# A change to a kernel

A Trainium2 kernel in raw Bass. Each change is traced through the code before it is run; then its result is given, and at the end why.

## The inputs

From the reference program:

~~~python
D_MODEL = 1024
BATCH = 1
SEQ = 256
DEPTH = 1
HEAD_DIM = 64
SB_HEADS = 8
MB_HEADS = 8
SB_WIDTH = SB_HEADS * HEAD_DIM
MB_WIDTH = MB_HEADS * HEAD_DIM
SB_QBLOCK = 128
MB_BLOCK = 256
MB_TOPK = 3
MB_QCHUNK = 64
REL_BUCKETS = 32
REL_MAX_DIST = 128
IN_WIDTH = 3 * SB_WIDTH + 3 * MB_WIDTH + 2 * D_MODEL
N_EXPERTS = 64
N_GROUPS = 8
TOPK_GROUPS = 4
TOPK_EXPERTS = 8
EXPERT_FF = 256
SHARED_FF = 256
ROUTED_SCALE = 2.5
MOE_ROW_BLOCK = 256
N_MOD = 6
EPS = 1e-6
NEG = -1e30
D_CONV = D_MODEL
CONV_WIDTH = 3
MLA_HEADS = 8
QK_NOPE = 128
QK_ROPE = 64
V_HEAD = 128
Q_LORA = 256
KV_LORA = 128
ROPE_THETA = 10000.0
Q_BLOCK = 128
MEM_LEN = 256
MEM_HEADS = 4
MEM_HEAD_DIM = D_MODEL // MEM_HEADS
N_EXPERTS_2 = 16
EXPERT_FF_2 = 1024
CAPACITY_FACTOR = 2
IN_COLS = 3 * D_CONV + Q_LORA + KV_LORA + QK_ROPE + 2 * D_MODEL
_drawn_inputs = setup_inputs
def setup_inputs(seed=0):
    out = dict(first_inputs(seed))
    for name, value in second_inputs(seed + 1).items():
        if name != "x":
            out[name + "_2"] = value
    return out
def setup_inputs(seed=0):
    import zlib
    import numpy as np
    out = dict(_drawn_inputs(seed))
    spreads = {}
    factors = {'norm_mix_g_2': 2.917,
     'conv_b_2': 4.249,
     'q_norm_g_2': 8.0,
     'kv_norm_g_2': 8.0,
     'b_gate_2': 8.0,
     'norm_mem_g_2': 8.0,
     'norm_memkv_g_2': 8.0,
     'norm_moe_g_2': 10.209,
     'norm_final_g_2': 8.031}
    for name, (base, spread) in spreads.items():
        noise = np.random.default_rng([zlib.crc32(name.encode()), seed]).standard_normal(out[name].shape)
        drawn = base * np.exp(spread * noise) if base else spread * noise
        out[name] = __import__('jax').numpy.asarray(drawn.astype(out[name].dtype))
    for name, factor in factors.items():
        out[name] = (out[name] * factor).astype(out[name].dtype)
    return out
~~~

## The kernel

This version passes the check below. Parts that the changes do not touch are left out, as marked.

~~~python
import math
from contextlib import ExitStack
import numpy as np
import concourse.bass as bass
from concourse import mybir
F32 = mybir.dt.float32
F32R = mybir.dt.float32r
I32 = mybir.dt.int32
ALU = mybir.AluOpType
ACT = mybir.ActivationFunctionType
AX = mybir.AxisListType.X
P = 128
D = 1024
KT = D // P
T = 256
# ... lines 16 to 18 left out
HEADS = 8
PAIRS = HEADS // 2
HD = 64
E1, FF1 = 64, 256
# ... lines 23 to 25 left out
PLANNED = 68
EXTRA = T * TOPK // 32
ITEMS = PLANNED + EXTRA + 4
ROUNDS1 = MIDDLE // 4
PASSES1 = 6 + 3 * ROUNDS1
# ... lines 31 to 37 stand in the diff
DMAS = [_n for _g in GATES + [4] for _n in [4] * _g + [2] * (_g // 2)]
FULL, WIDE, QUAD = ((0, 64), (1, 64)), ((0, 96), (1, 32)), ((0, 32), (1, 32), (2, 32), (3, 32))
E2, FF2, CAP2 = 16, 1024, 32
# ... lines 41 to 44 left out
RING, SLOT = 6, 4096
# ... lines 46 to 65 left out
    before = (r[:, None] < r[None, :]).astype(np.float32)
# ... lines 67 to 75 left out
    half = MLA_ROPE // 2
# ... lines 77 to 107 left out
ADA_FIRST, ADA = 4, 12
ADA_BEHIND = {2: (4,), 3: (5, 6), 4: (7, 8), 5: (9,)}
ADA_ORDER = (0, 2, 1, 3) + tuple(range(ADA_FIRST, ADA))
IN_A = {}
CHUNKS_A = [("w_ada", 512 * ADA_ORDER[_j], 512, 8) for _j in range(ADA_FIRST)]
for _c in range(10):
    IN_A[_c] = len(CHUNKS_A)
# ... lines 115 to 126 stand in the diff
        at.append(m)
        m += 1 if c[0] in WHOLE else 2
    return at, m
SLOT_A, NA = slots_of(CHUNKS_A, 0)
# ... lines 131 to 133 left out
SPLIT = [("a", n) for n, c in enumerate(CHUNKS_A) if c[0] not in WHOLE] + \
        [("b", n) for n, c in enumerate(CHUNKS_B) if c[0] not in WHOLE]
SPLIT_AT = {x: k for k, x in enumerate(SPLIT)}
JOBS = ["rel"]
JOBS += ["ms1", "sum1"] + [f"ada{_j}" for _j in range(ADA_FIRST)]
for _c in range(6):
    JOBS += [f"in{_c}_{_j}" for _j in range(2)] + {3: ["ms0"], 4: ["sum0"]}.get(_c, []) + [f"ada{_j}" for _j in ADA_BEHIND.get(_c, ())]
for _p in range(PAIRS):
# ... lines 142 to 148 stand in the diff
JOBS += ["fill0"]
for _p in range(HEADS // 2):
    _a, _b, _f = 2 * _p, 2 * _p + 1, 4 * _p
    JOBS += [f"ls{_a}", f"ls{_b}"] + [f"fill{_f + _n}" for _n in ((0, 1) if _p else (1, 2))]
    JOBS += [f"lp{_a}"] + ([f"fill{_f + 2}"] if _p else []) + [f"lp{_b}"] + ([] if _p else [f"fill{_f + 3}"]) + [f"lo{_a}"]
    JOBS += ([f"fill{_f + 3}"] if _p else []) + [f"lo{_b}"]
JOBS += [f"conv{j}" for j in range(4)] + [f"mla{j}" for j in range(4)] + ["mix0", "mix1", "mix2", "mix3"]
JOBS += ["mq0", "ms5", "mq1", "row5", "mq2", "mS0", "mS1", "mq3", "mP0", "mP1", "mS2", "mS3", "mO0", "mO1"]
JOBS += ["mP2", "mo0", "mP3", "mO2", "mo1", "mO3", "mo2", "mo3"]
# ... lines 158 to 164 stand in the diff
for _name in JOBS + JOBS2:
    if _name in PLACED:
        AT[_name] = (PLACED[_name], sum(b == PLACED[_name] for b, _ in AT.values()))
# ... lines 168 to 172 left out
assert len(AT) == len(JOBS) + len(JOBS2)
def last_uses(names):
    return list({AT[n][0]: n for n in names}.values())
def build(nc, a, out):
    ctx = ExitStack()
    with ctx:
        def sb(name, shape, dt=F32):
            return ctx.enter_context(nc.sbuf_tensor(name, shape, dt))
        def sem(name):
            return ctx.enter_context(nc.semaphore(name))
        ring_place = nc.sbuf_base
        sb("ring_place", [P, RING * SLOT + 8])
        ring_place += -ring_place % 32
        ring = nc.alloc_sbuf_tensor_at("ring", [P, RING, SLOT], F32, offset=ring_place)
        ring_r = nc.alloc_sbuf_tensor_at("ring_r", [P, RING, SLOT], F32R, offset=ring_place)
# ... lines 188 to 199 left out
        psum = ctx.enter_context(nc.psum_tensor("psum", [P, 8, 512], F32))
        bias_table = nc.dram_tensor("bias_table", (HEADS, PAD), F32, kind="Internal").ap()
        def buf(i, n=BUF, off=0):
            return arena[:, i * BUF + off:i * BUF + off + n]
# ... lines 204 to 208 left out
        before = cst[:, C_BEFORE:C_BEFORE + P]
        after = cst[:, C_AFTER:C_AFTER + P]
# ... lines 211 to 213 left out
        xT, hT = tiles(0), tiles(1)
        QK = tiles(2, 16)
        V1 = buf(4).rearrange("p (t f) -> p t f", t=TT)
        G1 = tiles(5, 16)
        merged = tiles(8)
# ... lines 219 to 225 stand in the diff
        late_rows = [buf(9, 512, 0), buf(9, 512, 512)]
        onehot = buf(6, T, 768)
        bias_st = buf(2, PAD)[0:HEADS, :]
# ... lines 229 to 264 left out
        shg_s, sha = (buf(10, 512, o).rearrange("p (k t) -> p k t", t=T) for o in (0, 512))
# ... lines 266 to 303 left out
        WHOLE_X = {"h1": hT, "merged": merged, "h4": hT, "conv": gbT, "mla": oT, "yn": yn, "h5": hT}
# ... lines 305 to 313 left out
        mem_normed, mem_moved = sem("memory_normed"), sem("memory_moved")
# ... lines 315 to 319 left out
        load_a = [sem(f"ring_slot{i}_loaded_a") for i in range(RING)]
        load_b = [sem(f"ring_slot{i}_loaded_b") for i in range(RING)]
        load_x = [sem(f"added_slot{i}_loaded") for i in range(RING2 - RING)]
# ... lines 323 to 342 left out
        table_ready = sem("item_table_ready")
        hn_high = sem("h_rows_high_ready")
# ... lines 345 to 350 stand in the diff
        act_squares = sem("squares_by_scalar_ready")
        u5_ready, u6_ready = (sem(n) for n in ("memory_input_gained", "second_moe_input_gained"))
# ... lines 353 to 364 left out
        def full(eng, name):
            eng.wait_ge(bank_full[AT[name][0]], AT[name][1] + 1)
            return bank(name)
        def evacuated(eng, name):
            eng.wait_ge(bank_free[AT[name][0]], AT[name][1] + 1)
        def frees(ins, name):
            ins.then_inc(bank_free[AT[name][0]], 1)
        def where(chunk_id):
            part, n = chunk_id
            chunks, at, base, loads = (CHUNKS_A, SLOT_A, 0, load_a) if part == "a" else (CHUNKS_B, SLOT_B, NA, load_b)
# ... lines 375 to 381 stand in the diff
        parted = (buf(8), buf(1))
        ONCE, PARTED = RING2, RING2 + 1
        def slot2(c, first):
# ... lines 385 to 393 left out
            s = (NA + NB + j) % RING
            return ring[:, s, :], load_b[s], sum(pieces(CHUNKS_B[m]) for m in range(len(CHUNKS_B)) if SLOT_B[m] % RING == s)
# ... lines 396 to 400 left out
        def split_views(k, q):
            s = where(SPLIT[k])[0]
            c = slice(q * SLOT // 4, (q + 1) * SLOT // 4)
            return ring[:, s, c], ring_r[:, s, c], ring_r[:, (s + 1) % RING, c]
        @block.sync
        def _(sp):
            def load(ap, spec, done):
                name, c0, cols, k = spec
                if spec[:3] == ("w_in_2", 3072, 512):
                    dst = ap.rearrange("p (k c) -> p k c", k=k)
# ... lines 411 to 420 stand in the diff
                        sp.dma_start(dst[:, 4 * h:4 * h + 4, :], a[name][0, 512 * h:512 * h + 512, 0:cols].rearrange("(k p) c -> p k c", p=P))\
                          .then_inc(landed, 16)
                else:
                    sp.dma_start(ap[:, 0:k * cols].rearrange("p (k c) -> p k c", k=k),
                                 a[name][0, :, c0:c0 + cols].rearrange("(k p) c -> p k c", p=P)).then_inc(done, 16)
            sp.dma_start(vec[:, :], a["vectors"]).then_inc(vec_in, 16)
            sp.dma_start(xT, a["x_columns"].rearrange("p (k t) -> p k t", t=T)).then_inc(x_in, 16)
            for n, spec in enumerate(CHUNKS_A):
                if SLOT_A[n] >= RING:
                    sp.wait_ge(used_a, SLOT_A[n] - RING + 1)
# ... lines 431 to 442 stand in the diff
            def reuse(m):
                if REUSED.get(m) == PIECES // 2:
                    sp.wait_ge(kv_made, PIECES)
                    sp.dma_start(down_sh, a["w_down_sh"][0].rearrange("(k p) c -> p k c", p=P)).then_inc(down_sh_in, 16)
                elif m in REUSED:
# ... lines 448 to 454 stand in the diff
                reuse(m)
                c = m % RING
                done = load_a[(NA + c) % RING]
                released(m, i)
                dst = ring[:, (NA + c) % RING, :].rearrange("p (e g k) -> p e g k", e=2, g=2)
                for j, e in enumerate((e0, e1)):
                    for g, w in enumerate(("w_gate_e", "w_up_e")):
                        src = a[w][0, e].rearrange("(p k) f -> p (k f)", p=P)
                        sp.dma_start(dst[:, j, g], src[:, k * FF1:(k + KT // 2) * FF1]).then_inc(done, 16)
            def down(m, e0, e1, i=0):
                reuse(m)
                c = m % RING
                done = load_a[(NA + c) % RING]
                released(m, i)
                dst = ring[:, (NA + c) % RING, :].rearrange("p (e k) -> p e k", e=2)
                for j, e in enumerate((e0, e1)):
                    sp.dma_start(dst[:, j], a["w_down_e"][0, e].rearrange("(p k) f -> p (k f)", p=P)).then_inc(done, 16)
# ... lines 472 to 478 left out
                down(m + 4, e[0], e[1], i)
                down(m + 5, e[2], e[3], i)
# ... lines 481 to 492 stand in the diff
                pair(21 + i * 12, es[2:4])
                quad(24 + i * 12, es[4:8])
            extra = sp.value_load(tab_i[0:1, PLANNED + EXTRA:PLANNED + EXTRA + 1], min_val=0, max_val=EXTRA // 4)
            turns = sp.snap(extra + 1)
            with sp.Fori(0, turns) as i:
                quad(STEADY, experts(i * 4 + (PLANNED - 4), 4), i * 6)
            for n, spec in enumerate(CHUNKS_B):
                m = SLOT_B[n] - NA
                if m < RING:
                    sp.wait_ge(used_a, turns * 6 + (NU + STEADY + m - RING + 1))
                else:
                    sp.wait_ge(used_b, m - RING + 1)
                load(ring[:, SLOT_B[n] % RING, :], spec, load_b[SLOT_B[n] % RING])
            def expert2(c, i, first):
                place, landed, _ = slot2(c, first)
                if c < 16:
                    dst = gate_and_up(c, first)
                    for g, w in enumerate(("w_exp_gate_2", "w_exp_up_2")):
                        src = a[w][0, i * 4 + (c // 4 + 4 * (not first))].rearrange("(p k) f -> p (k f)", p=P)
                        sp.dma_start(dst[g], src[:, (c % 4) * 2 * FF2:((c % 4) + 1) * 2 * FF2]).then_inc(landed, 16)
                else:
                    dst = place.rearrange("p (e f) -> p e f", e=4)
                    for j in range(4):
                        sp.dma_start(dst[:, j], a["w_exp_down_2"][0, i * 4 + (j + 4 * (not first)), (c - 16) * P:(c - 15) * P, :])\
                          .then_inc(landed, 16)
            for c in range(24):
                if c == ONCE:
                    full(sp, "mla3")
                elif c == PARTED:
                    full(sp, "gN3")
                elif c > PARTED:
                    sp.wait_ge(used_b, NB + c - RING2 - 1 + 2 * (c > 2 * RING2 + 1))
                elif ORDER2[c] in ("first added", "second added"):
                    full(sp, "mO3")
                else:
                    sp.wait_ge(used_b, NB + ORDER2[c] - RING + 1)
                expert2(c, 0, True)
            with sp.Fori(0, TURNS2 - 1) as i:
                for c in range(24):
                    sp.wait_ge(used_b, i * 24 + (NB + 24 + c - RING2 + 1))
                    expert2(c, i, False)
            for j in range(4):
                t, half = j // 2, slice(512 * (j % 2), 512 * (j % 2) + 512)
                evacuated(sp, f"oN{j}")
                sp.dma_start(out[0, t * P:(t + 1) * P, half], oN[:, t, half]).then_inc(out_done, 16)
            sp.wait_ge(out_done, 64)
# ... lines 539 to 541 left out
        def arrived_moe1(eng, m, i=None):
            s = (NA + m) % RING
            base = sum(pieces(CHUNKS_A[n]) for n in range(len(CHUNKS_A)) if SLOT_A[n] % RING == s)
            count = 16 * (base + sum(DMAS[m % RING:m + 1:RING]))
# ... lines 546 to 555 left out
        def _(pool):
# ... lines 557 to 568 left out
            full(pool, f"av{PAIRS - 1}")
# ... lines 570 to 576 left out
        def _(act):
            A = nc.scalar.activation
            def copy_out(name, dst, src=None):
                src = full(act, name) if src is None else src
                frees(A(dst, src, ACT.Copy), name)
            turns_a = [None]
            def high(k, quarters=range(4)):
                if k >= len(SPLIT):
                    return
                for q in quarters:
                    if k == 0 and q == 0:
                        act.wait_ge(first_in, 16)
                    if q == (2 if k == 0 else 0):
                        arrived(act, SPLIT[k])
                        part, n = SPLIT[k]
                        m = (SLOT_A if part == "a" else SLOT_B)[n] + 1
                        if part == "a":
                            if m >= RING:
                                act.wait_ge(used_a, m - RING + 1)
                        elif m - NA < RING:
                            act.wait_ge(used_a, turns_a[0] * 6 + (STEADY + m - RING + 1 + NU - NA))
                        else:
                            act.wait_ge(used_b, m - NA - RING + 1)
                    whole, _, hi = split_views(k, q)
                    A(hi, whole, ACT.Copy).then_inc(w_high, 1)
            def x_high_part(name, half):
                for q in (4 * half, 4 * half + 2):
                    k = slice(q, q + 2)
                    A(PARTS[name][0][:, k, :], WHOLE_X[name][:, k, :], ACT.Copy).then_inc(x_high, 1)
# ... lines 606 to 649 left out
            for p in range(PAIRS + 1):
                if p < PAIRS:
# ... lines 652 to 660 left out
                if p < PAIRS:
# ... lines 662 to 671 left out
                if p == PAIRS:
                    high(11, (0, 1))
                if p:
                    ps = full(act, f"av{p - 1}").rearrange("p (b t) -> p b t", b=2)
                    A(o_hi[:, p - 1::4, :], ps, ACT.Copy).then_inc(x_high, 1)
                if p < PAIRS:
                    high(7 + p, (0, 1))
                    if p:
                        full(act, f"av{p - 1}")
# ... lines 681 to 696 left out
            for k in range(KT):
                if k % 4 == 0:
                    act.wait_ge(normed, 2 + k // 4 + 1)
                A(hT[:, k, :], hT[:, k, :], ACT.Identity, bias=mod[:, 24 + k:25 + k]).then_inc(act_func, 1)
# ... lines 701 to 704 left out
            for j in range(4):
# ... lines 706 to 709 left out
                dst = hN_hi[:, t, :].rearrange("p (k c) -> p c k", k=KT)[:, 64 * half:64 * half + 64, :]
                A(dst, full(act, nm).rearrange("p (c k) -> p c k", k=KT), ACT.Copy).then_inc(hn_high, 1)
            frees(A(shg_s, full(act, "shg").rearrange("p (k t) -> p k t", t=T), ACT.Silu), "shg")
            copy_out("tabT", rT[0:64, :], full(act, "tabT")[0:64, :])
            for q in range(4):
                act.wait_ge(gathered, q + 1)
                A(xg1[:, 2 * q:2 * q + 2, 0:T], psum[:, 4 + 3 * (q % 2), :].rearrange("p (k c) -> p k c", k=2), ACT.Copy).then_inc(g_copied, 1)
            def moe1_pass(p, m, gu, j, i3=0, i12=0, late=0):
                d = 2 if gu == 4 else 1
                act.wait_ge(used_a, i12 + (NU + m + gu))
                A(gu_s, psum[:, 5, :], ACT.Copy).then_inc(gu_copied, 1)
                act.wait_ge(turned, i3 + (p + 1))
# ... lines 722 to 727 stand in the diff
                    if u >= PIECES // 2:
                        c0 = 512 * (u // 2 - 2)
                        A(memV[:, u % 2, c0:c0 + 512], psum[:, 5, :], ACT.Copy).then_inc(kv_copied, 1)
                    else:
                        A(memK[:, 2 * u:2 * u + 2, :], psum[:, 5, :].rearrange("p (k t) -> p k t", t=T), ACT.Copy).then_inc(kv_copied, 1)
                act.wait_ge(pT_copied, i3 + (p + 1))
                act.wait_ge(y0_done, i3 + (p + 1))
                A(y_hi[:, 0:512], psum[:, 4, :], ACT.Copy, scale=wslot[:, j:j + 1]).then_inc(y_high0, 1)
                act.wait_ge(used_a, i12 + (NU + m + gu + d))
# ... lines 737 to 746 stand in the diff
                moe1_pass(8, 24, 4, 2, i * 3, i * 12)
            act.wait_ge(table_ready, 1)
# ... lines 749 to 751 left out
            with act.Fori(0, turns1) as i:
                moe1_pass(PASSES1, STEADY, 4, 2, i, i * 6, late=1)
            kb = SPLIT_AT[("b", 0)]
            high(kb, (0, 1))
            def squares_of_x(j, done, dst=sq[1]):
                A(dst[:, 2 * j:2 * j + 2, :], xT[:, 2 * j:2 * j + 2, :], ACT.Square).then_inc(done, 1)
            def high_pair(name, j):
                A(PARTS[name][0][:, 2 * j:2 * j + 2, :], hT[:, 2 * j:2 * j + 2, :], ACT.Copy).then_inc(x_high, 1)
            for j in range(4):
                act.wait_ge(acc_read, j + 1)
                for k in (2 * j, 2 * j + 1):
                    ins = A(PARTS["h4"][0][:, k, :], xT[:, k, :], ACT.Copy, scale=g_both[:, k:k + 1])
# ... lines 764 to 855 left out
            def memory_high(h):
                A(mo_hi[:, 2 * h:2 * h + 2, :], full(act, f"mO{h}").rearrange("p (k t) -> p k t", t=T), ACT.Copy).then_inc(x_high, 1)
# ... lines 858 to 880 left out
            for j in range(4):
                nm = f"gN{j}"
                t, half = j // 2, j % 2
                dst = hN[:, t, :].rearrange("p (k c) -> p c k", k=KT)[:, 64 * half:64 * half + 64, :]
                frees(A(dst, full(act, nm).rearrange("p (c k) -> p c k", k=KT), ACT.Copy, scale=row_rstd[:, t:t + 1]), nm)
            act.sem_inc(y20_copied, 1)
            with act.Fori(0, TURNS2) as i:
                for e in range(4):
                    act.wait_ge(used_b, i * 24 + (NB + 4 * e + 4))
                    A(gu2_s, psum[:, 5 + 2 * (e % 2), :], ACT.Copy).then_inc(gu2_copied, 1)
# ... lines 891 to 896 left out
                A(y_s[:, 0:512], psum[:, 5, :], ACT.Copy).then_inc(y20_copied, 1)
            for j in range(4):
                act.wait_ge(acc_read, 5 + j)
                A(sq[1][:, 2 * j:2 * j + 2, :], xT[:, 2 * j:2 * j + 2, :], ACT.Square).then_inc(act_squares, 1)
                if j < 2:
                    for k in (2 * j, 2 * j + 1):
                        ins = A(hT[:, k, :], xT[:, k, :], ACT.Copy, scale=vcol("norm_final_g_2", k))
# ... lines 904 to 907 left out
            for j in (1, 3):
                frees(A(oN[:, j // 2, 512:D], full(act, f"oN{j}"), ACT.Copy, scale=rstd_col[:, j // 2:j // 2 + 1]), f"oN{j}")
        @block.vector
        def _(dve):
# ... lines 912 to 987 left out
            for c in range(6):
                if c == 5:
# ... lines 990 to 992 left out
                    ins.then_inc(mem_normed, 1)
# ... lines 994 to 1059 left out
            dve.wait_ge(mod_full, ADA - 2)
# ... lines 1061 to 1114 left out
            frees(V.tensor_copy(lg, ps[:, 0:P]), "route1")
            evacuated(dve, "route1")
# ... lines 1117 to 1170 left out
            frees(V.tensor_tensor(mod[:, 40:48], full(dve, "gate2")[:, 0:8], vcols("b_ada")[:, 40:48], ALU.add), "gate2")
            ps = full(dve, "rank1")
            frees(V.scalar_tensor_tensor(rk, ps[:, 0:P], FAR, sel, ALU.add, ALU.mult), "rank1")
            evacuated(dve, "rank1")
# ... lines 1175 to 1178 left out
            def item_part(w, nm):
                ps = full(dve, nm)[:, 0:TT * (PLANNED + EXTRA)].rearrange("p (t s) -> p t s", t=TT)
                dst = items[:, w, :, 0:PLANNED + EXTRA]
                frees(V.tensor_scalar(dst, ps, -FAR, None, ALU.add) if w == 0 else V.tensor_copy(dst, ps), nm)
# ... lines 1183 to 1215 left out
            ps = full(dve, "count1")
            V.tensor_copy(cnt, ps[E, 0:1])
            frees(V.tensor_copy(keyr, ps[E, E1:2 * E1]), "count1")
            evacuated(dve, "count1")
# ... lines 1220 to 1260 left out
            item_part(0, "itemR")
            item_part(1, "itemW")
            ps = full(dve, "eidx")
# ... lines 1264 to 1267 left out
            frees(V.tensor_copy(rt[0:1, 1990:1991], ps[0:1, PLANNED + EXTRA:PLANNED + EXTRA + 1]), "eidx")
            evacuated(dve, "eidx")
# ... lines 1270 to 1275 left out
            def gather_copy(n, width, c0, count):
                dve.wait_ge(gathered, count)
                b = psum[:, 4 + 3 * (n % 2), :]
                if width == T:
                    dst, src = xg1[:, 2 * n:2 * n + 2, c0:c0 + T], b.rearrange("p (k c) -> p k c", k=2)
                else:
                    dst, src = xg1[:, n, c0:c0 + width], b[:, 0:width]
                V.tensor_copy(dst, src).then_inc(g_copied, 1)
# ... lines 1284 to 1287 left out
            def moe1_pass(p, j, i3=0, copies=None, turn=None):
                if copies:
                    n, width, c0, count = copies
                    for q in range(2):
# ... lines 1292 to 1297 stand in the diff
                dve.wait_ge(y_high0, i3 + (p + 1))
                V.scalar_tensor_tensor(y_lo[:, 0:512], psum[:, 4, :], wslot[:, j:j + 1], y_hi32[:, 0:512], ALU.mult, ALU.subtract)
                if turn is not None:
                    transposed_copy(turn, i3 + (p + 2))
                dve.wait_ge(y_high1, i3 + (p + 1))
                V.scalar_tensor_tensor(y_lo[:, 512:D], psum[:, 7, :], wslot[:, j:j + 1], y_hi32[:, 512:D], ALU.mult, ALU.subtract)\
                 .then_inc(y_copied, 1)
            transposed_copy(0, 1)
# ... lines 1306 to 1314 stand in the diff
            onehots([(8, WIDE, 0), (10, WIDE, P)])
            moe1_pass(2, 0, turn=1)
# ... lines 1317 to 1339 left out
            with dve.Fori(0, turns1) as i:
                slot_weights(i * 4 + (PLANNED - 4), QUAD, 2)
                onehots([(i * 4 + (PLANNED - 4), QUAD, 2 * P)])
                transposed_copy(2, i + (PASSES1 + 1))
                for q in range(4):
                    gather_copy(q, T, P, i * 4 + (12 + KT * ROUNDS1 + q + 1))
                moe1_pass(PASSES1, 2, i)
# ... lines 1347 to 1360 left out
            def gained_pair(src, gain, j, done):
                for k in (2 * j, 2 * j + 1):
                    ins = V.tensor_scalar(hT[:, k, :], src[:, k, :], gain(k), None, ALU.mult)
# ... lines 1364 to 1398 left out
            def scaled_out(name, dst, by):
                ps = full(dve, name).rearrange("p (k t) -> p k t", t=T)
                frees(V.tensor_tensor(dst, ps, by.unsqueeze(1).to_broadcast([P, 2, T]), ALU.mult), name)
# ... lines 1402 to 1465 left out
            def fill_out(n):
                if n < 4:
                    scaled_out(f"fill{n}", gbT[:, 2 * n:2 * n + 2, :], rr)
                elif n >= 8:
# ... lines 1470 to 1652 left out
        def _(pe):
# ... lines 1654 to 1656 left out
            def start(name):
                opened.append(name)
                b, use = AT[name]
                if use:
                    pe.wait_ge(bank_free[b], use)
                return bank(name)
            def done(ins, name):
                ins.then_inc(bank_full[AT[name][0]], 1)
# ... lines 1665 to 1773 left out
            n0 = IN_A[9] - 9
# ... lines 1775 to 1791 left out
            for c in range(6):
# ... lines 1793 to 1795 left out
                for j in range(2):
# ... lines 1797 to 1799 left out
                    elif c:
# ... lines 1801 to 1815 left out
            def attend(p):
                ps = start(f"av{p}")
                pe.wait_ge(sb_a, p + 1)
                evacuated(pe, f"pT{p}")
                for b, pr in ((0, sc_a), (1, sc_pT)):
                    o = b * T
                    for t in range(TT):
                        for i in range(2):
                            v = V1[:, t, b * 512 + (2 * p + i) * HD:b * 512 + (2 * p + i + 1) * HD]
                            src, dst = (pr[:, i, 0:T], (o, o + T)) if t == 0 else (pr[:, i, T:W3], (o + P, o + T))
                            ins = mm(ps[64 * i:64 * i + 64, dst[0]:dst[1]], v, src, start=(t == 0), stop=(t == 1), skip_group_check=True)
                done(ins, f"av{p}")
            halves = (slice(0, 64), slice(64, 128))
            for p in range(PAIRS):
                start(f"zz{p}")
                q, k = [QK[r, p, :] for r in halves], [QK[r, 4 + p, :] for r in halves]
# ... lines 1832 to 1837 left out
                q, k = [QK[r, 8 + p, :] for r in halves], [QK[r, 12 + p, :] for r in halves]
# ... lines 1839 to 1845 left out
                if p == 1:
                    columns(ADA - 3).then_inc(mod_full, 1)
# ... lines 1848 to 1869 left out
            def branch(name, w, k0, m, ks, arriving=None):
                hi, lo = (part[:, k0:k0 + 4, :] for part in PARTS["O"])
                ps = start(name) if ks[0] == 0 else bank(name)
                for t in range(2):
                    c = slice((m + t) * P, (m + t + 1) * P)
                    for k in ks:
                        if t == 0 and arriving is not None:
                            pe.wait_ge(w_low, 4 * arriving + k + 1)
                        evacuated(pe, f"av{k}")
# ... lines 1879 to 1883 left out
            ws = chunk("a", n0 + 10, whole=False)
            branch("brs_0", ws, 0, 0, range(3), SPLIT_AT[("a", n0 + 10)])
            attend(PAIRS - 1)
            branch("brs_1", ws, 0, 2, range(3))
            wm = chunk("a", n0 + 11, whole=False)
            evacuated(pe, f"skip{PAIRS - 1}")
            branch("brm_0", wm, 4, 0, range(3), SPLIT_AT[("a", n0 + 11)])
            branch("brs_0", ws, 0, 0, (3,), SPLIT_AT[("a", n0 + 10)])
            branch("brm_0", wm, 4, 0, (3,), SPLIT_AT[("a", n0 + 11)])
            branch("brs_1", ws, 0, 2, (3,))
            branch("brm_1", wm, 4, 2, range(4))
            evacuated(pe, f"pT{PAIRS - 1}")
# ... lines 1896 to 1900 left out
            for j in range(4):
                if j % 2 == 0:
                    w = chunk("a", n0 + 12 + j // 2, whole=False)
                project(f"out{j}", w, ("merged", 0), 2 * (j % 2), None if j % 2 else SPLIT_AT[("a", n0 + 12 + j // 2)])
# ... lines 1905 to 1910 left out
            modulation(ADA - 2, n0 + 14)
            modulation(ADA - 1, n0 + 15)
            pe.wait_ge(wr1_in, 16)
            ps = start("logit1")
            for k in range(KT):
                pe.wait_ge(act_func, k + 1)
                r = E1 * (k % 2)
                ins = mm(ps[r:r + E1, 0:T], wr1[:, k, :], hT[:, k, :], start=(k < 2), stop=(k >= KT - 2))
# ... lines 1919 to 1925 left out
            def whole_piece(ps, w, src, piece):
                t, half = piece // 2, piece % 2
                for k in range(4 * half, 4 * half + 4):
                    ins = mm(ps[:, t * T:(t + 1) * T], w[:, k, t * P:(t + 1) * P], src[:, k, :], start=(k == 0), stop=(k == KT - 1))
                return ins
            def rows_of_h(prefix, after_first):
                for j in range(4):
                    ps = start(f"{prefix}{j}")
                    t, half = j // 2, j % 2
                    for k in range(4):
                        ins = turn(ps[:, k * P:(k + 1) * P], hT[:, 4 * half + k, t * P:(t + 1) * P], ident)
# ... lines 1937 to 1939 left out
            rows_of_h("hN", lambda: logits("route1", "logit1", E1, C_SUM1))
            gate2 = start("gate2")
# ... lines 1942 to 1951 stand in the diff
            mm(ps[:, 0:E1], before, sel[:, 0:E1], start=True, stop=True)
            mm(ps[:, E1:2 * E1], ones, sel[:, 0:E1], start=True, stop=False)
            done(mm(ps[:, E1:2 * E1], before, sel[:, E1:2 * E1], start=False, stop=True), "rank1")
            ps = start("count1")
            mm(ps[0:64, 0:1], sel[:, 0:E1], ones[:, 0:1], start=True, stop=False)
# ... lines 1957 to 1965 stand in the diff
            for i, src in enumerate((rk, wts)):
# ... lines 1967 to 1975 stand in the diff
                NI = PLANNED + EXTRA
                OH, CH = rt[0:64, 1700:1700 + NI], rt[0:64, 1440 + 3 * E1:1440 + 4 * E1]
                ps = start("itemR")
# ... lines 1979 to 1981 left out
                done(ins, "itemR")
                ps = start("itemW")
                for t in range(TT):
                    ins = mm(ps[:, t * NI:(t + 1) * NI], rT[0:64, T + t * P:T + (t + 1) * P], OH, start=True, stop=True)
                done(ins, "itemW")
                ps = start("eidx")
                mm(ps[0:1, 0:NI], cst[0:64, C_PIDX:C_PIDX + 1], OH, start=True, stop=True)
                done(mm(ps[0:1, NI:NI + 1], rt[0:64, 1417:1418], ones[0:64, 0:1], start=True, stop=True), "eidx")
# ... lines 1990 to 1993 left out
            for nm in ("hN0", "hN1", "hN2", "hN3", "gate2"):
# ... lines 1995 to 2015 left out
            def memory_piece(u):
                c, j = u // 2, u % 2
                if u == 0:
                    pe.wait_ge(mem_moved, 1)
                if j == 0:
                    pe.wait_ge(kv_in, 32 * (c + 1))
                for t in range(2 if c < 2 else 1):
                    for k in range(KT):
                        w = kv_w[c][k // 4][:, k % 4, :]
                        if c >= 2:
                            ins = mm(psum[:, 5, :], memM[:, k, j * P:(j + 1) * P], w, start=(k == 0), stop=(k == KT - 1))
                        else:
                            ins = mm(psum[:, 5, t * T:(t + 1) * T], w[:, (2 * j + t) * P:(2 * j + t + 1) * P], memM[:, k, :],
                                     start=(k == 0), stop=(k == KT - 1))
                ins.then_inc(kv_made, 1)
            def shared_down():
                pe.wait_ge(down_sh_in, 16)
                for m in range(KT):
                    for k in range(2):
                        mm(acc(m), down_sh[:, k, m * P:(m + 1) * P], sha[:, k, :], start=False, stop=False, skip_group_check=True)
            def moe1_pass(p, m, j, kind, prev, i3=0, turn_i=None, copied=None, nxt=None, turned_next=None, late=0):
                gu, d = (2, 1) if len(kind) == 2 else (4, 2)
                held = lambda s: ring[:, (NA + m + s) % RING, :].rearrange("p (e g k f) -> p e g k f", e=2, g=2, f=FF1)
                gate = lambda e, k: held(e // 2 + gu // 2 * (k // 4))[:, e % 2, :, k % 4, :]
                dn = [ring[:, (NA + m + gu + e // 2) % RING, :].rearrange("p (e k f) -> p e k f", e=2, k=2)[:, e % 2]
                      for e in range(gu)]
                width = 64 if kind is FULL else 32
                blocks = [e for e, n in kind for _ in range(n // width)]
                for s in range(gu // 2):
# ... lines 2045 to 2050 stand in the diff
                    if k == KT // 2:
                        for s in range(gu // 2, gu):
                            arrived_moe1(pe, m + s, turn_i)
# ... lines 2054 to 2063 left out
                if prev is not None:
                    pe.wait_ge(y_copied, i3 + p)
                def gu_turns():
                    pe.wait_ge(gu_copied, i3 + (p + 1))
                    pe.wait_ge(pT_copied, i3 + (p + 1))
# ... lines 2069 to 2092 left out
                        gather1(q, w, c0)
                    for r in rest:
                        scatter1(prev, *r, opens=(p == 1))
# ... lines 2096 to 2101 stand in the diff
                for e in range(d):
                    arrived_moe1(pe, m + gu + e, turn_i)
                for half in range(2):
# ... lines 2105 to 2115 left out
                if turned_next is not None:
                    onehot_turn(turned_next, i3 + (p + 2))
# ... lines 2118 to 2144 left out
            with pe.Fori(0, turns1) as i:
                last = 12 + KT * ROUNDS1
                pe.wait_ge(y_copied, i + PASSES1)
                scatter1(2, 0, KT)
                onehot_turn(2, i + (PASSES1 + 1))
# ... lines 2150 to 2155 left out
                moe1_pass(PASSES1, STEADY, 2, QUAD, None, i, i, copied=i * 4 + (last + 4), late=1)
            pe.wait_ge(y_copied, turns1 + PASSES1)
# ... lines 2158 to 2542 left out
~~~

## The check

Each version is built for the chip and then run in the instruction-level simulator with its race detector on. The run must end, and the outputs must be finite and agree with the reference within bounds. A version can fail by a data race, a semaphore race, a deadlock, NaN or inf, wrong values, a read of memory that it has not written, or a refusal by the build. The simulator fills memory that was never written with NaN and refuses most reads of bytes that still belong to an earlier tile.

## Change 1, to the kernel above

~~~diff
--- before.py
+++ after.py
@@ -31,7 +31,7 @@
 STEADY = 18 + 12 * ROUNDS1
 PIECES = 8
 PIECE_AT = {_p: _u for _u, _p in enumerate((10, 11, 13, 14, 16, 17, 19, 20))}
-DOWN_SH_AT = 22
+UP_SH_AT, DOWN_SH_AT = 8, 22
 FIRST_SLOT = [3 * _p for _p in range(6)] + [18 + 12 * _i + _m for _i in range(ROUNDS1) for _m in (0, 3, 6)]
 GATES = [2] * 6 + [2, 2, 4] * ROUNDS1
 REUSED = {FIRST_SLOT[_p] + GATES[_p] + 6: _u // 2 + 1 for _p, _u in PIECE_AT.items() if _u % 2}
@@ -115,12 +115,12 @@
     CHUNKS_A += [("w_in", 512 * _c, 512, 8)]
     CHUNKS_A += [("w_ada", 512 * _j, 512, 8) for _j in ADA_BEHIND.get(_c, ())]
 CHUNKS_A += [("w_branch_sb", 0, 1024, 4), ("w_branch_mb", 0, 1024, 4), ("w_out", 0, 512, 8), ("w_out", 512, 512, 8),
-             ("w_ada", 512 * (ADA - 2), 512, 8), ("w_ada", 512 * (ADA - 1), 512, 8), ("shared_gu", 0, 0, 0)]
+             ("w_ada", 512 * (ADA - 2), 512, 8), ("w_ada", 512 * (ADA - 1), 512, 8), ("shared_gate", 0, 0, 0)]
 CHUNKS_B = [("w_in_2", 3072, 512, 8), ("w_in_2", 0, 512, 8), ("w_in_2", 512, 512, 8), ("w_uq_2", 0, 1536, 2), ("w_ukv_2", 0, 2048, 1)]
 CHUNKS_B += [("w_in_2", _c, 512, 8) for _c in (1024, 1536, 2048, 2560, 3520, 4032, 4544, 5056)]
 CHUNKS_B += [(_w, _c, 512, 8) for _w in ("w_conv_out_2", "w_mla_out_2", "w_mix_out_2", "w_mem_q_2", "w_mem_out_2")
              for _c in (0, 512)]
-WHOLE = ("w_ada", "shared_gu", "w_uq_2", "w_ukv_2")
+WHOLE = ("w_ada", "shared_gate", "w_uq_2", "w_ukv_2")
 def slots_of(chunks, base):
     at, m = [], base
     for c in chunks:
@@ -142,7 +142,7 @@
     JOBS += [f"zz{_p}", f"ss{_p}", f"in{6 + _p}_0"] + ([f"av{_p - 1}"] if _p else []) + [f"in{6 + _p}_1", f"skip{_p}", f"pT{_p}"]
 JOBS += ["brs_0", f"av{PAIRS - 1}", "brs_1", "brm_0", "brm_1", "brs_2", "brm_2", "brs_3", "brm_3"]
 JOBS += ["out0", "out1", "out2", "ms2", "out3", "ada10", "ada11", "logit1"]
-JOBS += ["hN0", "route1", "hN1", "hN2", "hN3", "gate2", "shg", "rank1", "count1", "shu", "tabT", "start1", "itemR", "itemW", "eidx"]
+JOBS += ["hN0", "route1", "hN1", "hN2", "hN3", "gate2", "shg", "rank1", "count1", "tabT", "start1", "itemR", "itemW", "eidx"]
 JOBS += ["cq", "ckv", "ms34", "sum34"] + [f"xc{j}" for j in range(2)] + ["msq"] + [f"xc{j}" for j in range(2, 4)]
 JOBS += [f"qn{j}" for j in range(4)] + [f"qr{j}" for j in range(2)] + [f"kn{j}" for j in range(4)] + \
         [f"v{j}" for j in range(4)] + [f"rot{j}" for j in range(3)]
@@ -158,7 +158,7 @@
 JOBS += ["ms6", "logit2", "gN0", "row6", "route2", "gN1", "gN2", "gN3"]
 JOBS += ["affT", "selT", "rank2"]
 JOBS2 = ["ms7", "oN0", "row7", "oN1", "oN2", "oN3"]
-PLACED = {"gate2": 7, "count1": 7, "brs_0": 4, "brs_1": 5, "brm_0": 0, "brm_1": 1, "shu": 1, "tabT": 2, "start1": 0, "itemR": 3, "itemW": 0, "eidx": 2}
+PLACED = {"gate2": 7, "count1": 7, "brs_0": 4, "brs_1": 5, "brm_0": 0, "brm_1": 1, "tabT": 2, "start1": 0, "itemR": 3, "itemW": 0, "eidx": 2}
 for _p in range(PAIRS):
     PLACED |= {f"zz{_p}": 0, f"ss{_p}": 2, f"in{6 + _p}_0": 4, f"in{6 + _p}_1": 5, f"av{_p}": 6, f"skip{_p}": 0, f"pT{_p}": 2}
 AT, _next = {}, 0
@@ -219,7 +219,8 @@
         memK, memV = tiles(11), buf(12).rearrange("p (t f) -> p t f", t=TT)
         memN, memM = memK, tiles(1)
         sq, sq_g, sq_mem = [tiles(8), tiles(9)], tiles(7), tiles(12)
-        kv_w = [[buf(i).rearrange("p (k c) -> p k c", k=4) for i in (4, 7 if c else 12)] for c in range(PIECES // 2)]
+        kv_w = [[buf(i).rearrange("p (k c) -> p k c", k=4) for i in (4, 7)] for c in range(PIECES // 2)]
+        up_sh = buf(12).rearrange("p (k f) -> p k f", k=KT)
         csil = buf(6, 8, 256)
         cs32 = items.rearrange("p a t i -> p (a t i)")[:, 0:256].rearrange("p (k c) -> p k c", k=KT)
         ada_rows = [buf(6, 512, 1024), buf(6, 512, 1536)]
@@ -345,6 +346,7 @@
         y_high0, y_high1, y_copied = sem("y0_high_ready"), sem("y1_high_ready"), sem("y_split")
         pg_ready, pw_ready, gathered, g_copied = sem("onehot_ready"), sem("slot_weights_ready"), sem("gathered"), sem("gather_copied")
         gu_copied, turned, sil_ready, aT_ready = sem("gu_copied"), sem("gu_transposed"), sem("silu_ready"), sem("hidden_ready")
+        up_sh_in, up_made, up_copied = (sem(n) for n in ("shared_up_loaded", "shared_up_made", "shared_up_used"))
         y0_done, pT_done, pT_copied, scattered = (sem(n) for n in ("y0_done", "onehot_transposed", "onehot_copied", "scattered"))
         acc_read = sem("accumulators_read")
         down_sh_in = sem("shared_down_arrived")
@@ -375,7 +377,7 @@
             s = at[n] % RING
             return s, loads[s], 16 * sum(pieces(chunks[m]) for m in range(n + 1) if at[m] % RING == s)
         def pieces(spec):
-            return 2 if spec[0] == "shared_gu" or spec[:3] == ("w_in_2", 3072, 512) else 1
+            return 2 if spec[:3] == ("w_in_2", 3072, 512) else 1
         added = [buf(11, SLOT), buf(9, SLOT)]
         ORDER2 = (0, 1, "first added", "second added", 2, 3, 4, 5)
         once = buf(5, SLOT)
@@ -411,10 +413,9 @@
                     src = a[name][0].rearrange("(k p) c -> p k c", p=P)
                     sp.dma_start(dst[:, :, 0:448], src[:, :, 3072:3520]).then_inc(done, 16)
                     sp.dma_start(dst[:, :, 448:512], src[:, :, 3456:3520]).then_inc(done, 16)
-                elif name == "shared_gu":
-                    half = ap.rearrange("p (g k f) -> p g k f", g=2, k=KT)
-                    sp.dma_start(half[:, 0], a["w_gate_sh"][0].rearrange("(k p) f -> p k f", p=P)).then_inc(done, 16)
-                    sp.dma_start(half[:, 1], a["w_up_sh"][0].rearrange("(k p) f -> p k f", p=P)).then_inc(done, 16)
+                elif name == "shared_gate":
+                    dst = ap[:, 0:KT * FF1].rearrange("p (k f) -> p k f", k=KT)
+                    sp.dma_start(dst, a["w_gate_sh"][0].rearrange("(k p) f -> p k f", p=P)).then_inc(done, 16)
                 elif spec == CHUNKS_A[IN_A[0]]:
                     dst = ap.rearrange("p (k c) -> p k c", k=k)
                     for h, landed in enumerate((first_in, done)):
@@ -431,12 +432,10 @@
                 load(ring[:, SLOT_A[n] % RING, :], spec, load_a[SLOT_A[n] % RING])
                 if n == IN_A[3]:
                     sp.dma_start(memN, a["mem_columns"].rearrange("p (k t) -> p k t", t=T)).then_inc(mem_in, 16)
-            def memory_weights(c):
+            def memory_weights(c, halves=()):
                 if c:
                     sp.wait_ge(kv_made, 2 * c)
-                else:
-                    full(sp, f"av{PAIRS - 1}")
-                for h in range(2):
+                for h in range(2) if c else halves:
                     src = a["w_mem_kv_2"][0, 512 * h:512 * h + 512, 512 * c:512 * c + 512]
                     sp.dma_start(kv_w[c][h], src.rearrange("(k p) c -> p k c", p=P))\
                       .then_inc(kv_in, 16)
@@ -448,7 +447,7 @@
                     memory_weights(REUSED[m])
             def released(m, i):
                 if m == RING - 1:
-                    full(sp, "shu")
+                    full(sp, "shg")
                 else:
                     sp.wait_ge(used_a, i + ((NA if m < RING else NU) + m - RING + 1))
             def gate_up(m, e0, e1, k, i=0):
@@ -481,12 +480,15 @@
             def experts(col, n):
                 at = lambda j: slice(col + j, col + j + 1) if isinstance(col, int) else bass.ds(col + j, 1)
                 return [sp.value_load(tab_i[0:1, at(j)], min_val=0, max_val=E1 - 1) for j in range(n)]
-            memory_weights(0)
+            full(sp, f"av{PAIRS - 1}")
+            memory_weights(0, (0,))
+            sp.dma_start(up_sh, a["w_up_sh"][0].rearrange("(k p) f -> p k f", p=P)).then_inc(up_sh_in, 16)
             pair(0, (E1 - 4, E1 - 3))
             pair(3, (E1 - 2, E1 - 1))
             sp.wait_ge(table_ready, 1)
             for j in range(4):
                 pair(6 + 3 * j, [sp.value_load(tab_i[0:1, 4 + 2 * j + h:5 + 2 * j + h], min_val=0, max_val=E1 - 1) for h in range(2)])
+            memory_weights(0, (1,))
             for i in range(ROUNDS1):
                 es = experts(i * 8 + 12, 8)
                 pair(18 + i * 12, es[0:2])
@@ -722,6 +724,10 @@
                 if p:
                     act.wait_ge(aT_ready, i3 + p)
                 A(sil1, psum[:, 6, 0:256], ACT.Silu).then_inc(sil_ready, 1)
+                if not late and p + i3 == UP_SH_AT:
+                    act.wait_ge(up_made, 1)
+                    act.wait_ge(mem_normed, 1)
+                    A(memM, memN, ACT.Copy).then_inc(mem_moved, 1)
                 u = None if late else PIECE_AT.get(p + i3)
                 if u is not None:
                     act.wait_ge(kv_made, u + 1)
@@ -737,10 +743,6 @@
                 A(y_hi[:, 512:D], psum[:, 7, :], ACT.Copy, scale=wslot[:, j:j + 1]).then_inc(y_high1, 1)
             for p in range(6):
                 moe1_pass(p, 3 * p, 2, 2 if p == 5 else p % 2)
-                if p == 0:
-                    full(act, "shu")
-                    act.wait_ge(mem_normed, 1)
-                    A(memM, memN, ACT.Copy).then_inc(mem_moved, 1)
             for i in range(ROUNDS1):
                 moe1_pass(6, 18, 2, 0, i * 3, i * 12)
                 moe1_pass(7, 21, 2, 1, i * 3, i * 12)
@@ -1292,6 +1294,10 @@
                         gather_copy(q, width, c0, count + (q + 1))
                 dve.wait_ge(sil_ready, i3 + (p + 1))
                 V.tensor_tensor(aT1, sil1, psum[:, 6, 256:512], ALU.mult).then_inc(aT_ready, 1)
+                if p < PASSES1 and p + i3 == UP_SH_AT:
+                    dve.wait_ge(up_made, 1)
+                    evacuated(dve, "shg")
+                    V.tensor_tensor(sha, shg_s, psum[:, 5, :].rearrange("p (k t) -> p k t", t=T), ALU.mult).then_inc(up_copied, 1)
                 if copies:
                     for q in range(2, n):
                         gather_copy(q, width, c0, count + (q + 1))
@@ -1306,9 +1312,6 @@
             slot_weights(2, FULL, 1)
             onehots([(4, WIDE, 0), (6, WIDE, P)])
             moe1_pass(0, 0, turn=1)
-            ps = full(dve, "shu").rearrange("p (k t) -> p k t", t=T)
-            evacuated(dve, "shg")
-            frees(V.tensor_tensor(sha, shg_s, ps, ALU.mult), "shu")
             slot_weights(4, WIDE, 0)
             moe1_pass(1, 1, copies=(4, T, 0, 4), turn=0)
             slot_weights(6, WIDE, 1)
@@ -1942,10 +1945,10 @@
             columns(ADA - 2, gate2[:, 0:4], late_rows[0])
             done(columns(ADA - 1, gate2[:, 4:8], late_rows[1]), "gate2")
             arrived(pe, ("a", n0 + 16))
-            w = ring[:, SLOT_A[n0 + 16] % RING, :].rearrange("p (g k f) -> p g k f", g=2, k=KT)
+            w = ring[:, SLOT_A[n0 + 16] % RING, 0:KT * FF1].rearrange("p (k f) -> p k f", k=KT)
             ps_g = start("shg")
             for piece in range(3):
-                whole_piece(ps_g, w[:, 0], hT, piece)
+                whole_piece(ps_g, w, hT, piece)
             pe.wait_ge(route_ready, 2)
             sel = rt[:, 896:1024]
             ps = start("rank1")
@@ -1957,9 +1960,7 @@
             mm(ps[0:64, 0:1], sel[:, E1:2 * E1], ones[:, 0:1], start=False, stop=True)
             mm(ps[0:64, E1:2 * E1], ones[:, 0:64], sel[:, 0:E1], start=True, stop=False)
             done(mm(ps[0:64, E1:2 * E1], ones[:, 0:64], sel[:, E1:2 * E1], start=False, stop=True), "count1")
-            done(whole_piece(ps_g, w[:, 0], hT, 3), "shg")
-            ps_u = start("shu")
-            whole_piece(ps_u, w[:, 1], hT, 0)
+            done(whole_piece(ps_g, w, hT, 3), "shg")
             pe.wait_ge(route_ready, 3)
             ps = start("tabT")
             rk, wts = rt[:, 1152:1280], rt[:, 1024:1152]
@@ -1967,9 +1968,6 @@
                 for t in range(TT):
                     ins = turn(ps[0:64, i * T + t * P:i * T + (t + 1) * P], src[:, t * E1:(t + 1) * E1], ident)
             done(ins, "tabT")
-            for piece in range(1, 4):
-                ins = whole_piece(ps_u, w[:, 1], hT, piece)
-            done(ins, "shu")
             def order_items():
                 pe.wait_ge(route_ready, 5)
                 evacuated(pe, "tabT")
@@ -2045,6 +2043,8 @@
                     arrived_moe1(pe, m + s, turn_i)
                 if copied is not None:
                     pe.wait_ge(g_copied, copied)
+                if not late and p + i3 - 1 == UP_SH_AT:
+                    pe.wait_ge(up_copied, 1)
                 if not late and p + i3 - 1 in PIECE_AT:
                     pe.wait_ge(kv_copied, PIECE_AT[p + i3 - 1] + 1)
                 for k in range(KT):
@@ -2096,6 +2096,11 @@
                 u = None if late else PIECE_AT.get(p + i3)
                 if u is not None:
                     memory_piece(u)
+                if not late and p + i3 == UP_SH_AT:
+                    pe.wait_ge(up_sh_in, 16)
+                    for piece in range(4):
+                        ins = whole_piece(psum[:, 5, :], up_sh, hT, piece)
+                    ins.then_inc(up_made, 1)
                 if not late and p + i3 == DOWN_SH_AT:
                     shared_down()
                 pe.wait_ge(aT_ready, i3 + (p + 1))
~~~

### Trace

1. Hunks in order.
 - Constants: `UP_SH_AT = 8`.
 - `CHUNKS_A`, `WHOLE`: `shared_gu` becomes `shared_gate`.
 - `JOBS`, `PLACED`: `shu` (bank 1) goes.
 - Buffers: `kv_w[0][1]` moves from buf 12 to buf 7; new `up_sh` in buf 12.
 - Semaphores: `up_sh_in`, `up_made`, `up_copied`.
 - `pieces`: the shared chunk now counts 1.
 - SP: loads only the gate into the ring slot; half 0 of memory chunk 0 and `up_sh` load early, half 1 after four more pairs; `released(5)` waits on `shg`.
 - ACT: the `memM` copy moves from after pass 0 to pass 8, behind `up_made`.
 - DVE: the `sha` product moves to pass 8, between `aT_ready` and the gather copies from 2 up, reading bank 5.
 - PE: gate view narrowed, `shu` matmuls removed; pass 8 writes the up product into bank 5; pass 9 waits `up_copied`.

2. Does the ring count still agree? `pieces(shared_gate)` is 1 and one DMA increments `done` by 16. `where`, `arrived_moe1` and `spec` all use `pieces`, so the base falls by 16 together with the increments. The chunk stays in `WHOLE`, so it still takes one slot and `NA` is unchanged. For m = 5, `(NA + 5) % 6` is that last slot, and the wait is now on `shg`, whose `done` sits on piece 3, the last read of the gate. This closes.

3. Does removing `shu` disturb other banks? It was in `PLACED`, so only bank 1's use count drops, for writers and waiters alike through `AT`. The rule that hands out unplaced banks is in left-out lines; nothing printed ties it to a placed name.

4. Is `up_sh` written before its read, and free? SP loads it after `full(sp, "av3")`, the same point at which buf 12 was filled before. PE waits `up_sh_in` 16. `memV` shares buf 12, but ACT writes it only for u >= 4 (pass 14 on), after `kv_made`, which PE raises after the pass 8 matmuls. Closed by `act.wait_ge(kv_made, u + 1)`.

5. Does `memM` (buf 1, the same bytes as `hT`) overwrite `hT` too early? ACT waits `up_made` 1, which rides on the last up matmul. `memory_piece(0)` at pass 10 waits `mem_moved` 1. `mem_normed` covers `memN`. Closed.

6. Is `kv_w[0][1]` in buf 7 safe? Half 1 follows `pair(15)`, whose last slot, m = 17, waits `used_a` for NU + 12, so moe slots 0 to 11 (passes 0 to 3) are used. The full list of earlier buf 7 users is left out. `kv_in` reaches 32 only with both halves, as `pe.wait_ge(kv_in, 32)` requires. No fault is shown.

7. Which passes gather? The copy count reaches `12 + KT * ROUNDS1`. Four copies are ACT's initial ones, four more are `copies=(4, T, 0, 4)` in pass 1, and four more make the 12. The rest is 8 per round. A round has three passes of 128 columns (kinds sum to 128: 64+64, 96+32, 4 x 32), thus 384 columns, and `gather_copy`'s branch for `width != T` copies one k tile at a time, so n = 8. `PLANNED` = 68 is 12 + 8 x 7, so `ROUNDS1` is 7 if the rounds alone fill it. Round 0's columns must be gathered before pass 6, round 1's before pass 9. Columns for all three passes of round 0 stay in `xg1` until pass 8 has read its last; hence round 1's 8 gathers fall in pass 8. The DVE calls for rounds are left out, but the count and `xg1` reuse place them there.

8. DVE at pass 8 with n = 8: `for q in range(2): gather_copy(...)` empties banks 4 and 7 for q = 0, 1. Then it waits `sil_ready`, writes `aT1`, and now stops at `dve.wait_ge(up_made, 1)`. Only afterwards comes `for q in range(2, n): gather_copy`, copies 2 to 7.

9. PE at pass 8: where is `up_made` raised relative to the gathers? The printed tail reads `gather1(q, w, c0)`, then `for r in rest: scatter1(...)`, then `memory_piece`, then the new block with `ins.then_inc(up_made, 1)`, then `pe.wait_ge(aT_ready, ...)`. After that come the down arrivals and the two halves, which produce y into banks 4 and 7. So the gathers are before the up block; none can fall after it without mixing with y in banks 4 and 7.

10. Run it by hand. Gathers use `psum[:, 4 + 3 * (n % 2), :]`: q = 0, 2, 4, 6 in bank 4, and q = 1, 3, 5, 7 in bank 7. Gather 2 needs copy 0, gather 3 needs copy 1; both were made before `sil_ready`. Gather 4 needs bank 4 empty of gather 2, thus copy 2. Copy 2 is behind `up_made` on the DVE. `up_made` is behind gathers 4 to 7 on PE. The body of `gather1` is left out, but its bank can be reused only after `g_copied`, and that semaphore is what the copies raise.

11. Can something break the cycle? The Trainium skill's PSUM page says VectorE queues are strict FIFO and that matmuls start and complete in program order, so DVE cannot run copy 2 past its wait and PE cannot start the up matmuls ahead of gather 4. ACT's copies in the printed code are only the first four gathers. The memory pieces at passes 11, 14, 17 and 20 stand at the same PE place, but their reader is ACT, whose wait does not hold back the DVE's copies. The up product's reader is the DVE itself, which closes the loop.

12. Remaining places. Bank 5 otherwise holds: the pass 9 gate matmuls wait `up_copied`, at the spot of `kv_copied`. `p < PASSES1` keeps the Fori call out, and 8 is met once (p = 8, i3 = 0). `shg_s` and `sha` are separate halves of buf 10, and `evacuated(dve, "shg")` orders `shg_s`. The operand is legal: DVE takes one PSUM input and writes SBUF.

13. Weighing: the bookkeeping and buffer moves close, with buf 7's earlier users only partly visible. The cycle at pass 8 is independent of timing: PE waits for copy 2 before gather 4, DVE waits for `up_made` before copy 2, and PE raises `up_made` only after the gathers. The forecast is a deadlock at pass 8, resting on eight gathers there, which the counts support.

Verdict before the run: it deadlocks (chance of passing: 10 in 100).

### Result

The version deadlocked.

~~~text
DeadlockException: Deadlock detected!
simulate(): machine quiescent with 40 timeline(s) still parked — deadlock:
  core 0 I-13408: parked on SemWait { wait: SyncWait { sync_type: semaphore, id: 135, ant_name: Some("chunks_used_a"), wait_mode: sem_ge_imm, wait_value: Some(69), wait_reg: None }, receive_overhead_ns: 0 }
  core 0 I-2247: parked on SemWait { wait: SyncWait { sync_type: semaphore, id: 203, ant_name: Some("scattered"), wait_mode: sem_ge_imm, wait_value: Some(4), wait_reg: None }, receive_overhead_ns: 8 }
  core 0 I-2652: parked on SemWait { wait: SyncWait { sync_type: semaphore, id: 198, ant_name: Some("shared_up_made"), wait_mode: sem_ge_imm, wait_value: Some(1), wait_reg: None }, receive_overhead_ns: 4 }
  core 0 I-4061: parked on SemWait { wait: SyncWait { sync_type: semaphore, id: 198, ant_name: Some("shared_up_made"), wait_mode: sem_ge_imm, wait_value: Some(1), wait_reg: None }, receive_overhead_ns: 11 }
  core 0 I-8262: parked on SemWait { wait: SyncWait { sync_type: semaphore, id: 192, ant_name: Some("gather_copied"), wait_mode: sem_ge_imm, wait_value: Some(23), wait_reg: None }, receive_overhead_ns: 29 }
[cut]
~~~

## Trying a fix

Step 10 found it. After 12 initial and 8 round 0 copies, the wait for gather_copied 23 is gather 4 needing round 1's copy 2. Two parked shared_up_made waits for 1 match ACT and DVE. The message is cut. The product must follow copies 2 to 7.

~~~diff
--- before.py
+++ after.py
@@ -1295,11 +1295,11 @@
                 dve.wait_ge(sil_ready, i3 + (p + 1))
                 V.tensor_tensor(aT1, sil1, psum[:, 6, 256:512], ALU.mult).then_inc(aT_ready, 1)
+                if copies:
+                    for q in range(2, n):
+                        gather_copy(q, width, c0, count + (q + 1))
                 if p < PASSES1 and p + i3 == UP_SH_AT:
                     dve.wait_ge(up_made, 1)
                     evacuated(dve, "shg")
                     V.tensor_tensor(sha, shg_s, psum[:, 5, :].rearrange("p (k t) -> p k t", t=T), ALU.mult).then_inc(up_copied, 1)
-                if copies:
-                    for q in range(2, n):
-                        gather_copy(q, width, c0, count + (q + 1))
                 dve.wait_ge(y_high0, i3 + (p + 1))
                 V.scalar_tensor_tensor(y_lo[:, 0:512], psum[:, 4, :], wslot[:, j:j + 1], y_hi32[:, 0:512], ALU.mult, ALU.subtract)
~~~

All eight copies now come before the DVE waits for up_made, so PE can finish its gathers and reach the up product. PE needs up_copied only at pass 9, and aT_ready is already raised, so the new order closes no other cycle. The counts stay the same. The remaining risk is what the deadlock hid: the earlier users of buf 7 for kv_w[0][1] are left out, and so is the line that waits for scattered 4. Chance of passing: 82 in 100.

The patched version passed the check.

The run confirms that moving the DVE product behind the copy loop clears the deadlock and exposes no second fault in the simulator; the patched version was not run on a chip. It cures the fault and keeps the whole change. It gives up only the product's place ahead of copies 2 to 7. The count of eight copies in pass 8, and of 8 for round 0, rests on left-out calls.

## Why change 1 failed

The deciding rule is from the Trainium skill's PSUM page: VectorE's queue is strict FIFO and matmuls run in program order, so neither engine can step past the wait that blocks it. A chip would therefore hang as well; not run there.

Before the change, `for q in range(2, n)` followed `aT_ready` directly, with no wait on a later product of the PE between them.

The trace in hindsight. The forecast was right, and by the real cause. Steps 8 to 10 decided it. The parked count fits step 7's base and the second batch of gathers in pass 8; the message alone does not show that the batch is eight.

Step 4 is false in "u >= 4 (pass 14 on)": `PIECE_AT` is built from (10, 11, 13, 14, 16, ...), so u = 4 is pass 16. The closure stands. Three smaller slips change nothing either. In step 1, six pairs stand between the two halves of memory chunk 0, not four: `pair(0, ...)`, `pair(3, ...)` and the loop of four. In step 2, `spec` is only the parameter of `pieces`, not a user of it. In step 12, `shg_s` and `sha` are separate 512-column pieces of buf 10, not halves: `kv_w` views a whole buf as 4 x 512 columns.

Step 7's "so `ROUNDS1` is 7" is a wrong guess, it is 6: `MIDDLE` is left out, and the steady loop starts at `PLANNED - 4` = 64. Its placing of the gathers rested on left-out calls, as did step 10's wait for `g_copied`. Step 6's doubt about buf 7 is settled for the simulator only, by the patched version, which keeps that placement.

To carry over. When a new wait is put on an in-order engine, check which of that engine's later instructions the producer of the awaited semaphore itself needs first, such as copies that free an alternating PSUM bank.
